# Token-major sum of squares for the first norm, full-height low part of the filter weights, and alternating PSUM tags for the FFN projections

A Trainium2 kernel in Tile, reviewed for correctness before it was run.

## The reference

~~~python
import math
import jax, jax.numpy as jnp
from jax import lax
import numpy as np
D_MODEL = 2048
BATCH = 1
SEQ = 512
DEPTH = 1
D_MIX = D_MODEL
D_A = D_MIX // 2
D_B = D_MIX - D_A
N_HEADS_A = 8
HD_A = D_A // N_HEADS_A
N_GROUPS_B = 8
CHUNK = 128
CONV_W = 3
EMB_DIM = 33
N_BANDS = (EMB_DIM - 1) // 2
FILTER_ORDER = 64
DECAY_TARGET = 1e-2
FAST_DECAY_PCT = 0.3
SLOW_DECAY_PCT = 1.5
D_FF = 5504
D_IN = 2 * D_A + 3 * D_B
EPS = 1e-6
kernel_name = "hybrid_sgu_hyena_convglu_encoder"
def rms_norm(x, g):
    xf = x.astype(jnp.float32)
    y = xf * lax.rsqrt(jnp.mean(xf * xf, axis=-1, keepdims=True) + EPS)
    return (y * g.astype(jnp.float32)).astype(x.dtype)
def dwconv3(x, w, b):
    xp = jnp.pad(x, ((0, 0), (1, 1), (0, 0)))
    return xp[:, :-2] * w[0] + xp[:, 1:-1] * w[1] + xp[:, 2:] * w[2] + b
def positional_features(L):
    t = jnp.linspace(0.0, 1.0, L, dtype=jnp.float32)[:, None]
    w = (2.0 * math.pi / L) * jnp.arange(L, dtype=jnp.float32)[:, None]
    f = jnp.linspace(1e-4, N_BANDS - 1, N_BANDS, dtype=jnp.float32)[None]
    z = jnp.concatenate([t, jnp.cos(f * w), -jnp.sin(f * w)], axis=-1)
    return z, t
def hyena_filter(L, w1, b1, w2, b2, w3, b3, freq, wout):
    f32 = jnp.float32
    z, t = positional_features(L)
    fr = freq.astype(f32)
    h = jnp.sin(fr * (z @ w1.astype(f32) + b1.astype(f32)))
    h = jnp.sin(fr * (h @ w2.astype(f32) + b2.astype(f32)))
    h = jnp.sin(fr * (h @ w3.astype(f32) + b3.astype(f32)))
    h = h @ wout.astype(f32)
    max_decay = math.log(DECAY_TARGET) / FAST_DECAY_PCT
    min_decay = math.log(DECAY_TARGET) / SLOW_DECAY_PCT
    deltas = jnp.abs(jnp.linspace(min_decay, max_decay, D_B, dtype=f32))
    window = jnp.exp(-t * jnp.concatenate([deltas, deltas])[None])
    h = h * window
    h_fwd, h_bwd = h[:, :D_B], h[:, D_B:]
    k = jnp.concatenate([h_fwd, jnp.zeros((1, D_B), f32), h_bwd[:0:-1]], axis=0)
    l1 = jnp.sum(jnp.abs(k), axis=0, keepdims=True)
    return k / (l1 + EPS)
def bidir_long_conv(v, k):
    L = v.shape[1]
    V = jnp.fft.rfft(v.astype(jnp.float32), n=2 * L, axis=1)
    K = jnp.fft.rfft(k, n=2 * L, axis=0)
    return jnp.fft.irfft(V * K[None], n=2 * L, axis=1)[:, :L]
def setup_inputs(seed: int = 0) -> dict:
    key = jax.random.key(seed)
    ks = jax.random.split(key, 32)
    def nrm(k, shape, scale):
        return jax.random.normal(k, shape, jnp.float32) * scale
    def gain(k, shape):
        return 1.0 + 0.02 * jax.random.normal(k, shape, jnp.float32)
    Dp = DEPTH
    return {
        "x": nrm(ks[0], (BATCH, SEQ, D_MODEL), 1.0),
        "norm1_g": gain(ks[1], (Dp, D_MODEL)),
        "w_in": nrm(ks[2], (Dp, D_MODEL, D_IN), D_MODEL ** -0.5),
        "sgu_norm_g": gain(ks[3], (Dp, D_A)),
        "sgu_w": nrm(ks[4], (Dp, N_HEADS_A, CHUNK, CHUNK), CHUNK ** -0.5),
        "sgu_b": gain(ks[5], (Dp, N_HEADS_A, CHUNK)),
        "hy_conv_w": nrm(ks[6], (Dp, CONV_W, 3 * D_B), CONV_W ** -0.5),
        "hy_conv_b": nrm(ks[7], (Dp, 3 * D_B), 0.02),
        "hy_f_w1": nrm(ks[8], (Dp, EMB_DIM, FILTER_ORDER), EMB_DIM ** -0.5),
        "hy_f_b1": nrm(ks[9], (Dp, FILTER_ORDER), 0.1),
        "hy_f_w2": nrm(ks[10], (Dp, FILTER_ORDER, FILTER_ORDER), FILTER_ORDER ** -0.5),
        "hy_f_b2": nrm(ks[11], (Dp, FILTER_ORDER), 0.1),
        "hy_f_w3": nrm(ks[12], (Dp, FILTER_ORDER, FILTER_ORDER), FILTER_ORDER ** -0.5),
        "hy_f_b3": nrm(ks[13], (Dp, FILTER_ORDER), 0.1),
        "hy_f_freq": gain(ks[14], (Dp, FILTER_ORDER)),
        "hy_f_wout": nrm(ks[15], (Dp, FILTER_ORDER, 2 * D_B), FILTER_ORDER ** -0.5),
        "hy_d_skip": nrm(ks[16], (Dp, D_B), 1.0),
        "outnorm_a_g": gain(ks[17], (Dp, D_A)),
        "outnorm_b_g": gain(ks[18], (Dp, D_B)),
        "w_out": nrm(ks[19], (Dp, D_MIX, D_MODEL), D_MIX ** -0.5),
        "norm2_g": gain(ks[20], (Dp, D_MODEL)),
        "ffn_w_up": nrm(ks[21], (Dp, D_MODEL, 2 * D_FF), D_MODEL ** -0.5),
        "ffn_dw_w": nrm(ks[22], (Dp, CONV_W, D_FF), CONV_W ** -0.5),
        "ffn_dw_b": nrm(ks[23], (Dp, D_FF), 0.02),
        "ffn_w_down": nrm(ks[24], (Dp, D_FF, D_MODEL), D_FF ** -0.5),
        "final_g": gain(ks[25], (D_MODEL,)),
    }
def reference(x, norm1_g, w_in, sgu_norm_g, sgu_w, sgu_b, hy_conv_w, hy_conv_b,
              hy_f_w1, hy_f_b1, hy_f_w2, hy_f_b2, hy_f_w3, hy_f_b3, hy_f_freq,
              hy_f_wout, hy_d_skip, outnorm_a_g, outnorm_b_g, w_out, norm2_g,
              ffn_w_up, ffn_dw_w, ffn_dw_b, ffn_w_down, final_g):
    B, L, _ = x.shape
    n_chunks = L // CHUNK
    for l in range(DEPTH):
        h = rms_norm(x, norm1_g[l])
        p = h @ w_in[l]
        a_u = p[..., :D_A]
        a_v = p[..., D_A:2 * D_A]
        b_in = p[..., 2 * D_A:]
        zu = jax.nn.gelu(a_u, approximate=False)
        zv = rms_norm(jax.nn.gelu(a_v, approximate=False), sgu_norm_g[l])
        zv = zv.reshape(B, n_chunks, CHUNK, N_HEADS_A, HD_A)
        s = jnp.einsum('hij,bcjhd->bcihd', sgu_w[l], zv)
        s = s + sgu_b[l].T[None, None, :, :, None]
        y_a = zu * s.reshape(B, L, D_A)
        b_c = dwconv3(b_in, hy_conv_w[l], hy_conv_b[l])
        bx0 = b_c[..., :D_B]
        bx1 = b_c[..., D_B:2 * D_B]
        bv = b_c[..., 2 * D_B:]
        k = hyena_filter(L, hy_f_w1[l], hy_f_b1[l], hy_f_w2[l], hy_f_b2[l],
                         hy_f_w3[l], hy_f_b3[l], hy_f_freq[l], hy_f_wout[l])
        u = bv * bx1
        yc = bidir_long_conv(u, k).astype(x.dtype) + u * hy_d_skip[l]
        y_b = bx0 * yc
        merged = jnp.concatenate([rms_norm(y_a, outnorm_a_g[l]),
                                  rms_norm(y_b, outnorm_b_g[l])], axis=-1)
        x = x + merged @ w_out[l]
        h = rms_norm(x, norm2_g[l])
        gv = h @ ffn_w_up[l]
        g = dwconv3(gv[..., :D_FF], ffn_dw_w[l], ffn_dw_b[l])
        val = gv[..., D_FF:]
        x = x + (jax.nn.gelu(g, approximate=False) * val) @ ffn_w_down[l]
    return rms_norm(x, final_g)
_first_inputs = setup_inputs
def setup_inputs(seed=0):
    import zlib
    import numpy as np
    out = dict(_first_inputs(seed))
    spreads = {}
    factors = {'sgu_norm_g': 7.714,
     'sgu_b': 7.231,
     'hy_conv_b': 2.989,
     'hy_f_b1': 7.845,
     'hy_f_b2': 7.543,
     'hy_f_b3': 5.288,
     'hy_f_freq': 8.0,
     'outnorm_a_g': 5.229,
     'outnorm_b_g': 5.114,
     'norm2_g': 4.725,
     'ffn_dw_b': 6.721,
     'final_g': 2.728}
    for name, (base, spread) in spreads.items():
        noise = np.random.default_rng([zlib.crc32(name.encode()), seed]).standard_normal(out[name].shape)
        drawn = base * np.exp(spread * noise) if base else spread * noise
        out[name] = __import__('jax').numpy.asarray(drawn.astype(out[name].dtype))
    for name, factor in factors.items():
        out[name] = (out[name] * factor).astype(out[name].dtype)
    return out
_narrow_inputs = setup_inputs
def setup_inputs(seed=0):
    out = dict(_narrow_inputs(seed))
    wider = {'sgu_norm_g': 4.72, 'sgu_b': 4.7, 'outnorm_a_g': 3.3, 'outnorm_b_g': 3.33, 'final_g': 3.07}
    for name, times in wider.items():
        mean = out[name].mean()
        out[name] = (mean + times * (out[name] - mean)).astype(out[name].dtype)
    return out
_drawn_inputs = setup_inputs
def setup_inputs(seed=0):
    import zlib
    import numpy as np
    out = dict(_drawn_inputs(seed))
    spreads = {}
    factors = {}
    for name, (base, spread) in spreads.items():
        noise = np.random.default_rng([zlib.crc32(name.encode()), seed]).standard_normal(out[name].shape)
        drawn = base * np.exp(spread * noise) if base else spread * noise
        out[name] = __import__('jax').numpy.asarray(drawn.astype(out[name].dtype))
    for name, factor in factors.items():
        out[name] = (out[name] * factor).astype(out[name].dtype)
    return out
~~~

## The kernel before

This version passed the check below.

Parts that the change does not touch are left out, as marked.

~~~python
import math
from contextlib import ExitStack
from itertools import chain
import numpy as np
import concourse.bass as bass
import concourse.tile as tile
from concourse import mybir
from concourse.masks import make_identity
from concourse._compat import with_exitstack
F32 = mybir.dt.float32
F32R = mybir.dt.float32r
AF = mybir.ActivationFunctionType
ALU = mybir.AluOpType
P = 128
D = 2048
L = 512
NT = L // P
KD = D // P
DA = 1024
CB = 1024
DFF = 5504
NFF = DFF // P
EMB = 33
FO = 64
EPS = 1e-6
NH = 8
CC = 256
NCC = CB // CC
TWO_PI = 2.0 * math.pi
# ... lines 30 to 32 left out
MAGIC = 1.5 * 2.0**23
PI_F = 3.1415925
@with_exitstack
def encoder_kernel(ctx: ExitStack, tc: tile.TileContext, a: dict, out: bass.AP):
    nc = tc.nc
    ACT, DVE, POOL, PE, SP = nc.scalar, nc.vector, nc.gpsimd, nc.tensor, nc.sync
    def f32(ap):
        return ap.bitcast(F32)
    def pool(name, side=None, space=None, stack=None):
# ... lines 42 to 46 left out
        return (stack or ctx).enter_context(tc.tile_pool(**kw))
    psum = pool("psum", space=bass.MemoryType.PSUM)
    def bank(name):
        return psum.tile([P, 512], F32, tag="mm", name=name, bufs=4)
    def sbank(name):
        return psum.tile([P, 512], F32, tag="sd", name=name, bufs=4)
# ... lines 53 to 59 left out
    plan = []
    def plan_proj(src, c0, nf):
        plan.extend((src, k0, 2, c0, nf * P) for k0 in range(0, KD, 2))
    def plan_down(gi):
# ... lines 64 to 91 left out
    def load_raw(key):
        src, k0, nk, c0, n = key
        raw = wp.tile([P, 2, 512], F32, tag="raw", name="raw", bufs=3)
# ... lines 95 to 100 left out
        return raw
    def exact_pair(hi, lo, src, eng=DVE):
        ACT.copy(hi, src)
        eng.tensor_tensor(lo, src, f32(hi), ALU.subtract)
# ... lines 105 to 108 left out
    def split_to(n):
        while st_["split"] < min(n, len(plan)):
# ... lines 111 to 114 left out
            hi = wp.tile([P, 2, 512], F32R, tag="hi", name="hi", bufs=3)
            lo = wp.tile([P, 2, 512], F32R, tag="lo", name="lo", bufs=3)
# ... lines 117 to 140 left out
    hH = Apool.tile([P, KD, L], F32R, name="hH")
    hL = Apool.tile([P, KD, L], F32R, name="hL")
    xs = ExitStack()
    xpool = pool("x", side="right", stack=xs)
    NCOL = a["cols"].shape[1]
    cols1 = const.tile([P, KD + 4], F32, name="cols1")
    ACT.dma_start(cols1, a["cols"][:, : KD + 4])
    fcol = cols1[:, KD:]
    cols = const.tile([P, NCOL], F32, name="cols")
# ... lines 150 to 154 left out
    xq = [xpool.tile([P, 4, L], F32, tag="xq", name="xq", bufs=4) for _ in range(4)]
    def load_x(k, n):
        SP.dma_start(xq[k // 4][:, k % 4 : k % 4 + n, :], a["xT"][:, k : k + n, :])
    load_x(0, 1)
    dma_to(1)
# ... lines 160 to 167 left out
    ident = const.tile([P, P], F32, name="ident")
    make_identity(nc, ident)
    ones = const.tile([P, P], F32, name="ones")
    DVE.memset(ones, 1.0)
    nhalf = const.tile([P, 1], F32, name="nhalf")
    DVE.memset(nhalf, -0.5)
    early = const.tile([P, 1], F32, name="early")
    ACT.activation(early, nhalf, AF.Square)
    left = ExitStack()
    ylp = pool("yl", stack=left)
    def yl(name, dt=F32):
        return ylp.tile([P, L], dt, tag="yl", name=name, bufs=8)
    def rsqrt(r, ss, n):
        DVE.tensor_scalar(r, ss, 1.0 / n, EPS, ALU.mult, ALU.add)
        POOL.tensor_tensor(r, r, nhalf.broadcast_to(list(r.shape)), ALU.pow)
    def rms_col(acc, n, name):
        nt = acc.shape[-1] // P
        o = sbank("mc")
        for t in range(nt):
            PE.matmul(o[:, t : t + 1], acc[:, t * P : (t + 1) * P], ones[:, 0:1], start=True, stop=True)
        r = const.tile([P, NT], F32, tag="rc", name=name, bufs=3)
        rsqrt(r[:, :nt], o[:, :nt], n)
        return r
    def row_of(r, name, nt=NT):
        o = sbank("mr")
        for t in range(nt):
            PE.matmul(o[:, t * P : (t + 1) * P], r[:, t : t + 1].broadcast_to([P, P]), ident, start=True, stop=True)
        row = const.tile([P, L], F32, tag="rb", name=name, bufs=2)
        ACT.copy(row[:, : nt * P], o[:, : nt * P])
        return row
    def square_into(acc, src, tmp, first, eng=None):
        if first:
            ACT.activation(acc, src, AF.Square)
        else:
            ACT.activation(tmp, src, AF.Square)
            (eng or POOL).tensor_tensor(acc, acc, tmp, ALU.add)
    def split_scaled(h, l, src, g):
        ACT.activation(h, src, AF.Copy, scale=g)
        DVE.scalar_tensor_tensor(l, src, g, f32(h), ALU.mult, ALU.subtract)
    acc1 = const.tile([P, L], F32, tag="acc", name="acc1", bufs=1)
    def split_x(k, n):
        for k in range(k, k + n):
            split_scaled(hH[:, k, :], hL[:, k, :], xq[k // 4][:, k % 4, :], col("norm1", k))
    def square_x(k, n):
        for k in range(k, k + n):
            sq = xpool.tile([P, L], F32, tag="sq", name="sq", bufs=4)
            square_into(acc1, xq[k // 4][:, k % 4, :], sq, k == 0)
    khat_d = dram.tile([NCC, P, 4 * 2 * CC], F32, name="khat_d")
    rl1 = const.tile([P, CB // P], F32, name="rl1")
    fs = ExitStack()
    fm = pool("mlp", stack=fs)
    zw = fm.tile([EMB, L + FO], F32, name="zw")
    ACT.dma_start(zw, a["zw"])
    zT, fw1 = zw[:, :L], zw[:, L:]
    fw2 = fm.tile([FO, 3 * FO], F32, name="fw2")
    ACT.dma_start(fw2, a["fw2"])
    hcur = [zT]
    def mlp_mm(i):
        hp = sbank("hp")
        n = FO if i < 2 else P
        w = (fw1, fw2[:, :FO], fw2[:, FO:])[i]
        PE.matmul(hp[:n, :], w, hcur[-1], start=True, stop=True)
        return hp[:n, :]
    def mlp_sin(hp, i):
        n_ = hp.shape[0]
        s = fm.tile([P, L], F32, tag="s", name="s", bufs=1)[:n_, :]
        DVE.tensor_scalar(s, hp, fcol[:n_, i : i + 1], fcol[:n_, 3:4], ALU.add, ALU.mult)
        n = fm.tile([P, L], F32, tag="n", name="n", bufs=1)[:n_, :]
        DVE.tensor_scalar(n, s, 1.0 / TWO_PI, MAGIC, ALU.mult, ALU.add)
        DVE.tensor_scalar(n, n, MAGIC, None, ALU.subtract)
        for c in (C1, C2, C3):
            DVE.scalar_tensor_tensor(s, n, -c, s, ALU.mult, ALU.add)
        DVE.tensor_scalar(s, s, PI_F, -PI_F, ALU.min, ALU.max)
        h = fm.tile([P, L], F32, tag="h", name="h", bufs=1)[:n_, :]
        ACT.activation(h, s, AF.Sin)
        hcur.append(h)
    h3 = fm.tile([P, L], F32R, name="h3")
    h0 = fm.tile([P, P], F32R, name="h0")
    def mlp_out():
        h = hcur[-1]
        t = fm.tile([P, L], F32R, name="h3t")
        ACT.copy(t, h)
        ACT.copy(h3[:FO, :], h[:FO, :])
        DVE.tensor_tensor(h3[FO:, :], h[FO:, :], f32(t[FO:, :]), ALU.subtract)
        DVE.tensor_copy(h0, f32(h3[:, :P]))
        DVE.tensor_scalar(h0[:, 0:1], f32(h0[:, 0:1]), 0.0, None, ALU.mult)
    def load_pair(H, Lo, raw, src, eng=ACT):
        eng.dma_start(raw, src)
        return lambda: exact_pair(H, Lo, raw)
    def forward_mm(cs, tab, rH, rL):
        Hs, Ls = tab
        res = []
        for half in range(2):
            o = sbank("fw")
            ov = o.rearrange("p (m c) -> p m c", m=2)
            for m in range(2):
                r = 2 * half + m
                mm3(ov[:, m, :], Hs[:, r, cs, :], Ls[:, r, cs, :], rH[:, r, :], rL[:, r, :], True, True)
            res.append(o)
        return res
    def butterfly(G, U, T):
        DVE.tensor_tensor(G[:, 0, :, 0, :], U[:, :, 0, :], U[:, :, 1, :], ALU.add)
        DVE.tensor_tensor(G[:, 1, :, 0, :], U[:, :, 0, :], U[:, :, 1, :], ALU.subtract)
        DVE.tensor_tensor(G[:, 0, 0, 1, :], T[:, 0, 0, :], T[:, 1, 1, :], ALU.subtract)
        DVE.tensor_tensor(G[:, 0, 1, 1, :], T[:, 1, 0, :], T[:, 0, 1, :], ALU.add)
        DVE.tensor_tensor(G[:, 1, 0, 1, :], T[:, 0, 0, :], T[:, 1, 1, :], ALU.add)
        DVE.tensor_tensor(G[:, 1, 1, 1, :], T[:, 1, 0, :], T[:, 0, 1, :], ALU.subtract)
    tabH = fm.tile([P, 4, 2, P], F32R, name="tabH")
    tabL = fm.tile([P, 4, 2, P], F32R, name="tabL")
    tab_pair = load_pair(tabH, tabL, fm.tile([P, 4, 2, P], F32, name="traw"), a["fwd"], SP)
    SP.dma_start(cols, a["cols"])
    def filter_pieces(tab):
        fp = fm
        def load(c):
            wr = fp.tile([P, 2, CC], F32, tag="wr", name="wr", bufs=2)
            ACT.dma_start(wr, a["wout"][:, :, c * CC : (c + 1) * CC])
            win = fp.tile([P, NT, CC], F32, tag="win", name="win", bufs=1)
            ACT.dma_start(win, a["win"][:, :, c * CC : (c + 1) * CC])
            return wr, win
        def split_w(wr):
            wH = fp.tile([P, 2, CC], F32R, tag="wH", name="wH", bufs=1)
            wL = fp.tile([FO, 2, CC], F32R, tag="wL", name="wL", bufs=1)
            ACT.copy(wH, wr)
            DVE.tensor_tensor(wL, wr[:FO], f32(wH[:FO]), ALU.subtract)
            return wH, wL
        def norm(c, ab):
            lp = sbank("lp")
            for i in range(2):
                PE.matmul(lp[:, i : i + 1], ab[:, i * P : (i + 1) * P], ones[:, 0:1], start=True, stop=True)
            rr = rl1[:, 2 * c : 2 * c + 2]
            DVE.tensor_scalar(rr, lp[:, 0:2], EPS, None, ALU.add)
            DVE.reciprocal(rr, rr)
            DVE.tensor_scalar(rr, rr, 1.0 / 512.0, None, ALU.mult)
        wr, win = load(0)
        yield
        wH, wL = split_w(wr)
        ab = None
        yield
        fp = pool("filt", stack=fs)
        for c in range(NCC):
            hh = []
            for d in range(2):
                h = fp.tile([P, NT, CC], F32, tag=f"h{d}", name=f"h{d}", bufs=1)
                for half in range(2):
                    o = sbank("fh")
                    ov = o.rearrange("p (m c) -> p m c", m=2)
                    for m in range(2):
                        tt = half * 2 + m
                        lh = h0 if d == 1 and tt == 0 else h3[:, tt * P : (tt + 1) * P]
                        PE.matmul(ov[:, m, :], lh, wH[:, d, :], start=True, stop=False)
                        PE.matmul(ov[:, m, :], lh[:FO], wL[:, d, :], start=False, stop=True)
                    hs = slice(half * 2, half * 2 + 2)
                    DVE.tensor_tensor(h[:, hs, :], ov, win[:, hs, :], ALU.mult)
                hh.append(h)
            if c + 1 < NCC:
                fp, keep_fp = fm, fp
                wr, win = load(c + 1)
                fp = keep_fp
            kout = fp.tile([P, 2, 2, 2, CC], F32, tag="kh", name="kh", bufs=1)
            U = fp.tile([P, 2, 2, CC], F32, tag="U", name="U", bufs=1)
            T = fp.tile([P, 2, 2, CC], F32, tag="T", name="T", bufs=1)
            def part(op):
                s = fp.tile([P, NT, CC], F32, tag="t", name="ksum", bufs=2)
                POOL.tensor_tensor(s, hh[0], hh[1], op)
                sH = fp.tile([P, NT, CC], F32R, tag="kH", name="kH", bufs=1)
                sL = fp.tile([P, NT, CC], F32R, tag="kL", name="kL", bufs=1)
                exact_pair(sH, sL, s)
                return sH, sL
            def combine(cs, b):
                od = fp.tile([P, 512], F32, tag="od", name="od", bufs=1)
                ACT.copy(od, b[1])
                DVE.tensor_tensor(U[:, cs].rearrange("p m c -> p (m c)"), b[0], od, ALU.add)
                DVE.tensor_tensor(T[:, cs, 0, :], b[0][:, :CC], od[:, :CC], ALU.subtract)
            def turned(cs, tab, rH, rL):
                for o, r in zip(xs_, (1, 3)):
                    mm3(o[:, cs * CC : (cs + 1) * CC], tab[0][:, r, cs, :], tab[1][:, r, cs, :],
                        rH[:, r, :], rL[:, r, :], True, True)
            pr = part(ALU.add)
            yield
# ... lines 347 to 350 left out
            b0 = forward_mm(0, tab, *pr)
            xs_ = [sbank("fx") for _ in range(2)]
            turned(1, tab, *pr)
            yield
            combine(0, b0)
            pr = part(ALU.subtract)
            if c + 1 < NCC:
                fp, keep_fp = fm, fp
                wH, wL = split_w(wr)
                fp = keep_fp
            yield
            yield
# ... lines 363 to 365 left out
            for d in range(2):
                m = fp.tile([P, NT, CC], F32, tag="t", name="mag", bufs=2)
                ACT.activation(m, hh[d], AF.Abs)
                mag.append(m)
            yield
            od = fp.tile([P, 512], F32, tag="od", name="od", bufs=1)
            ACT.copy(od, xs_[1])
            DVE.tensor_tensor(
                T[:, :, 1, :], xs_[0].rearrange("p (s c) -> p s c", s=2), od.rearrange("p (s c) -> p s c", s=2),
                ALU.subtract,
            )
            combine(1, b1)
            POOL.tensor_tensor(mag[0], mag[0], mag[1], ALU.add)
            yield
            butterfly(kout, U, T)
            SP.dma_start(khat_d[c], kout.rearrange("p i s m c -> p (i s m c)"))
            ab = fp.tile([P, CC], F32, tag="ab", name="ab", bufs=1)
            DVE.tensor_reduce(ab, mag[0].rearrange("p t c -> p c t"), mybir.AxisListType.X, ALU.add)
        yield
        norm(NCC - 1, ab)
    def projA(src, c0, nf, done, rhs=None):
        ps = [bank("pa") for _ in range(nf)]
        for k0 in range(0, KD, 2):
            hi, lo = next_unit((src, k0, 2, c0, nf * P))
            for kk in range(2):
                k = k0 + kk
                bh, bl = rhs(k) if rhs else (hH[:, k, :], hL[:, k, :])
                for f in range(nf):
                    fs_ = slice(f * P, (f + 1) * P)
                    mm3(ps[f], hi[:, kk, fs_], lo[:, kk, fs_], bh, bl, k == 0, k == KD - 1)
                if k == KD - 1:
                    done(ps)
                yield
    au = []
    def gate_a(ps):
        es = []
        for o in ps:
            e = yl("au")
            DVE.tensor_tensor(e, o, r1, ALU.mult)
            es.append(e)
        for e in es:
            ACT.activation(e, e, AF.Gelu)
        au.extend(es)
    yps = []
    def ut(name, dt=F32, shape=None):
        return yps[0].tile(shape or [P, L], dt, tag="u", name=name, bufs=8)
    def xt(name, dt=F32, shape=None):
        return yps[0].tile(shape or [P, L], dt, tag="xb", name=name, bufs=8)
    gv = [[None] * 2 for _ in range(NT)]
    ssv = const.tile([P, NT, 2], F32, name="ssv")
    def projB(g):
        ps = [bank("pv") for _ in range(NT)]
        for k0 in range(0, KD, 2):
            hi, lo = next_unit((w_in, k0, 2, DA + g * 512, 512))
            for kk in range(2):
                k = k0 + kk
                for t in range(NT):
                    ts_ = slice(t * P, (t + 1) * P)
                    mm3(ps[t], hH[:, k, ts_], hL[:, k, ts_], hi[:, kk, :], lo[:, kk, :], k == 0, k == KD - 1)
                if k == KD - 1:
                    for t in range(NT):
                        gv[t][g] = ut("gv")
                        ACT.activation(gv[t][g], ps[t], AF.Gelu, scale=r1c[:, t : t + 1])
                    for t in range(NT):
                        sq = mp.tile([P, 512], F32, tag="t0", name="sq", bufs=3)
                        ACT.activation(sq, gv[t][g], AF.Square, accum_out=ssv[:, t, g : g + 1])
                yield
    hy = (lambda i: ("cw", i), lambda i: ("cw", 24 + i), lambda i: ("cw", 48 + i), lambda i: ("cb", i))
# ... lines 434 to 438 left out
    def conv3(pl, ps, r, names, fb, to=None):
        w0, w1, w2_, b = (lambda i, n=n: col(*n(fb + i)) for n in names)
        es = []
        for o in ps:
            e = pl.tile([P, L], F32, tag="ev", name="ev", bufs=4)
            if to:
                DVE.tensor_tensor(eo(e), pairs(o), pairs(r), ALU.mult)
            else:
                DVE.tensor_tensor(e, o, r, ALU.mult)
            es.append(e)
        for f, e in enumerate(es):
            d = to(f) if to else pl.tile([P, L], F32, tag="cv", name="cv", bufs=2)
            ACT.activation(d, e, AF.Identity, bias=b(f), scale=w1(f))
            if to:
                moves = ((P, L, 0, w0), (1, P, 3 * P, w0), (0, 3 * P, P, w2_), (3 * P, L - 1, 1, w2_))
            else:
                moves = ((1, L, 0, w0), (0, L - 1, 1, w2_))
            for a_, z_, from_, w in moves:
# ... lines 457 to 459 left out
    def passing(name):
        return lambda f: mp.tile([P, L], F32, tag="cv", name=name, bufs=2)
    def take_x1(ps):
        n = len(ug)
        for f, cv in conv3(mp, ps, r1, hy, 8 + n, lambda f: ut("u")):
            ug.append(cv)
    def take_v(g):
        def take(ps):
            for f, cv in conv3(mp, ps, r1, hy, 16 + g * 4, passing("v")):
                t = ug[g * 4 + f]
                POOL.tensor_tensor(t, t, cv, ALU.mult)
        return take
    def take_x0(ps):
        for f, cv in conv3(mp, ps, r1, hy, len(x0), lambda f: xt("x0")):
            x0.append(cv)
    main = chain(
        projA(w_in, 0, 4, gate_a), projA(w_in, 512, 4, gate_a), projB(0), projB(1),
# ... lines 477 to 481 left out
    def go_to(n):
        while pos[0] < n:
            next(main)
            pos[0] += 1
    fgen = filter_pieces((tabH, tabL))
    split_x(0, 1)
    split_to(1)
    split_x(1, 1)
    go_to(1)
    hp = mlp_mm(0)
    split_x(2, 2)
    mlp_sin(hp, 0)
    square_x(0, 2)
    go_to(2)
    split_x(4, 2)
    square_x(2, 2)
    go_to(3)
    split_x(6, 2)
    square_x(4, 2)
    go_to(4)
    split_x(8, 2)
    go_to(5)
    hp = mlp_mm(1)
    mlp_sin(hp, 1)
    square_x(6, 2)
    go_to(6)
    split_x(10, 2)
    next(fgen)
    go_to(7)
    split_x(12, 2)
    square_x(8, 2)
    go_to(8)
    hp = mlp_mm(2)
    mlp_sin(hp, 2)
    split_x(14, 2)
    square_x(10, 2)
    tab_pair()
    go_to(9)
    square_x(12, 2)
    next(fgen)
    go_to(10)
    mlp_out()
    square_x(14, 2)
    xs.close()
    n = 12
    go_to(n)
    r1c = rms_col(acc1, D, "r1c")
    while next(fgen, 0) is None:
        n += 1
        go_to(n)
        if n == 14:
            r1 = row_of(r1c, "r1")
    assert n < 47, n
    fs.close()
    yps.append(pool("y", stack=left))
    yp = yps[0]
    ms = ExitStack()
    mp = pool("mix", side="right", stack=ms)
    go_to(47)
    sb = mp.tile([P, NH, P], F32, name="sb")
# ... lines 542 to 544 left out
    w2 = mp.tile([P, NH, 2, P], F32R, name="w2")
    go_to(49)
    raw = wp.tile([P, NH, P], F32, tag="raw", name="raw", bufs=3)
    ACT.dma_start(raw, a["sguT"])
    go_to(51)
    exact_pair(w2[:, :, 0, :], w2[:, :, 1, :], raw)
    go_to(64)
    yh = []
    ya_l = []
    def sgu_pieces():
        rv = const.tile([P, NT], F32, name="rv")
        DVE.tensor_tensor(rv, ssv[:, :, 0], ssv[:, :, 1], ALU.add)
        rsqrt(rv, rv, DA)
        acc_a = const.tile([P, L], F32, tag="acc", name="acc_a", bufs=1)
        def zsplit(h):
            zs = gv_of(h)
            zH = xt("zH", F32R, [P, NT, P])
            zL = xt("zL", F32R, [P, NT, P])
            for t in range(NT):
                ACT.activation(zH[:, t, :], zs[t], AF.Copy, scale=rv[:, t : t + 1])
            for t in range(NT):
                DVE.scalar_tensor_tensor(
                    zL[:, t, :], zs[t], rv[:, t : t + 1], f32(zH[:, t, :]), ALU.mult, ALU.subtract
                )
            return zH, zL
        def gv_of(h):
            return [gv[t][h // 4][:, (h % 4) * P : (h % 4 + 1) * P] for t in range(NT)]
        z = [zsplit(0)]
        yield
        for h in range(NH):
            if h + 1 < NH:
                z.append(zsplit(h + 1))
            zH, zL = z[h]
            obs = []
            for half in range(2):
                o = sbank("sg")
                for j in range(2):
                    t = half * 2 + j
                    dst = o[:, j * 256 : (j + 1) * 256]
                    PE.matmul(dst, zH[:, t, :], w2[:, h, :, :], start=True, stop=False)
                    PE.matmul(dst, zL[:, t, :], w2[:, h, :, :], start=False, stop=True)
                obs.append(o.rearrange("p (t w i) -> p t w i", t=2, w=2))
            st = mp.tile([P, NT, P], F32, tag="t0", name="st", bufs=3)
            for half in range(2):
                tl = mp.tile([P, 2, P], F32, tag="tl", name="tl", bufs=2)
                ACT.copy(tl, obs[half][:, :, 1, :])
                DVE.tensor_tensor(st[:, half * 2 : half * 2 + 2, :], obs[half][:, :, 0, :], tl, ALU.add)
            sbb = sb[:, h, :].unsqueeze(1).broadcast_to([P, NT, P])
            DVE.scalar_tensor_tensor(st, st, col("sgu", h), sbb, ALU.mult, ALU.add)
            ya = au[h]
            POOL.tensor_tensor(ya, ya, st.rearrange("p t i -> p (t i)"), ALU.mult)
            sq = mp.tile([P, 512], F32, tag="t0", name="sq", bufs=3)
# ... lines 597 to 603 left out
        for h in range(NH):
            ya = mp.tile([P, L], F32, tag="t0", name="yan", bufs=3)
            DVE.tensor_tensor(ya, au[h], ra, ALU.mult)
            H = yp.tile([P, L], F32R, tag="yh", name="yh", bufs=8)
# ... lines 608 to 626 left out
    tabH = tabp.tile([P, 4, 2, P], F32R, name="tabH")
    tabL = tabp.tile([P, 4, 2, P], F32R, name="tabL")
    invH = tabp.tile([P, 8, CC], F32R, name="invH")
    invL = tabp.tile([P, 8, CC], F32R, name="invL")
# ... lines 631 to 635 left out
    ):
        split = load_pair(H, Lo, wp.tile(list(H.shape), F32, tag="raw", name="raw", bufs=3), src)
# ... lines 638 to 646 left out
    xacc = kp.tile([P, KD, L], F32, name="xacc")
# ... lines 648 to 650 left out
    def out_group(half, q, ys, done):
        ps = [(sbank if half and q % 2 else bank)("po") for _ in range(4)]
        for k0 in range(0, 8, 2):
            hi, lo = next_unit((w_out, half * 8 + k0, 2, q * 512, 512))
            for kk in range(2):
# ... lines 656 to 661 left out
                yield
    def done_a(q, ps):
        for f, o in enumerate(ps):
            ACT.copy(xacc[:, 4 * q + f, :], o)
    def quad(tag):
        return dp.tile([P, 2, 2, CC], F32, tag=tag, name=tag, bufs=1)
    def flat(ap):
        return ap.rearrange("p m c -> p (m c)")
    def spl(name):
        return dp.tile([P, 4, CC], F32R, tag="spl", name=name, bufs=4)
    yb = {}
    acc_b = const.tile([P, L], F32, tag="acc", name="acc_b", bufs=1)
    conv = {}
    def load_kh(c):
        kh = dp.tile([P, 2, 2, 2 * CC], F32, tag="kh", name="kh", bufs=1)
# ... lines 677 to 690 left out
    def products(c):
        bs = conv[c].pop("b")
        G = dp.tile([P, 2, 2, 2, CC], F32, tag="G", name="G", bufs=1)
        U, T = quad("U"), quad("T")
# ... lines 695 to 717 left out
    def spectra(c, par):
        G, U, T = conv[c]["Y"]
# ... lines 720 to 787 left out
    def h2_tiles(pl, q):
        return pl.tile([P, 4, L], F32R, name=f"h2H{q}"), pl.tile([P, 4, L], F32R, name=f"h2L{q}")
    h2 = []
    def done_b(q, ps):
        ts_ = []
        for f, o in enumerate(ps):
            t = bo.tile([P, L], F32, tag="ev", name="tb", bufs=4)
            DVE.tensor_tensor(t, o, rbs[0], ALU.mult)
            ts_.append(t)
        for f, t in enumerate(ts_):
            x_ = xacc[:, 4 * q + f, :]
# ... lines 799 to 801 left out
    def load_res():
        q = len(res)
        t = bo.tile([P, 4, L], F32, tag="res", name="res", bufs=1)
        SP.dma_start(t, a["xT"][:, 4 * q : 4 * q + 4, :])
        res.append(t)
    def norm2(q):
        H, Lo = h2[q]
        if q == 0:
            ss2s.append(const.tile([P, L], F32, tag="acc", name="ss2", bufs=1))
        ss2 = ss2s[0]
        for f in range(4):
            k = 4 * q + f
            split_scaled(H[:, f, :], Lo[:, f, :], xacc[:, k, :], col("norm2", k))
            sq = (bo if q < 3 else A3).tile([P, L], F32, tag="ev", name="sq2", bufs=4 if q < 3 else 2)
            square_into(ss2, xacc[:, k, :], sq, k == 0)
    ybk = lambda k: yb[k]
    main = chain(*[out_group(1, q, ybk, done_b) for q in range(4)])
# ... lines 819 to 830 left out
    A2 = pool("A2", side="right", stack=a2s)
    h2.append(h2_tiles(A2, 0))
    load_res()
    go_to(5)
    rbc.append(rms_col(acc_b, 1024, "rbc"))
    go_to(7)
    rbs.append(row_of(rbc[0], "rbb"))
    for q in range(1, 4):
        go_to(8 * q + 2)
        load_res()
        norm2(q - 1)
        if q < 3:
            h2.append(h2_tiles(A2, q))
    go_to(32)
    left.close()
    A3 = pool("A3", side="right", stack=a2s)
    h2.append(h2_tiles(A3, 3))
    fst = ExitStack()
    ff = pool("ffn", stack=fst)
    fw = (lambda i: ("fw", i), lambda i: ("fw", NFF + i), lambda i: ("fw", 2 * NFF + i), lambda i: ("fb", i))
    act, gates = {}, {}
    def hk(k):
        H, Lo = h2[k // 4]
        return H[:, k % 4, :], Lo[:, k % 4, :]
    def gate(gi):
        j0, nf = groups[gi]
        def take(ps):
            gg = []
            for f, cv in conv3(ff, ps, r2[0], fw, j0):
                g_ = ff.tile([P, L], F32, tag="gg", name="gg", bufs=5)
                ACT.activation(g_, cv, AF.Gelu)
                POOL.tensor_tensor(g_, g_, r2[0], ALU.mult)
                gg.append(g_)
            gates[gi] = gg
        return projA(w_up, j0 * P, nf, take, hk)
    def value(gi):
        j0, nf = groups[gi]
        def take(ps):
            aH = ff.tile([P, 4, L], F32R, tag="aH", name="aH", bufs=2)
            aL = ff.tile([P, 4, L], F32R, tag="aL", name="aL", bufs=2)
            gg = gates.pop(gi)
            for f, o in enumerate(ps):
                DVE.tensor_tensor(gg[f], gg[f], o, ALU.mult)
            for f in range(nf):
                exact_pair(aH[:, f, :], aL[:, f, :], gg[f])
            act[gi] = (aH, aL)
        return projA(w_up, DFF + j0 * P, nf, take, hk)
    def down(gi):
        j0, nf = groups[gi]
        aH, aL = act.pop(gi)
        for q in range(4):
            ps = [sbank("pd") for _ in range(4)]
            for k0 in range(0, nf, 2):
                nk = min(2, nf - k0)
                hi, lo = next_unit((w_dn, j0 + k0, nk, q * 512, 512))
                for kk in range(nk):
                    k = k0 + kk
                    for f in range(4):
                        fs_ = slice(f * P, (f + 1) * P)
                        mm3(ps[f], hi[:, kk, fs_], lo[:, kk, fs_], aH[:, k, :], aL[:, k, :], k == 0, k == nf - 1)
                if k0 + nk == nf:
                    for f, o in enumerate(ps):
                        x_ = xacc[:, 4 * q + f, :]
                        DVE.tensor_tensor(x_, x_, o, ALU.add)
                yield
    r2 = []
    for kind, gi in ffn_order:
        if kind == "gate":
            g = gate(gi)
            if gi == 0:
                for n, _ in enumerate(g):
                    if n == 1:
                        norm2(3)
                    if n == 9:
                        r2c = rms_col(ss2s[0], D, "r2c")
                    if n == 11:
                        r2.append(row_of(r2c, "r2"))
            else:
                drain(g)
        elif kind == "value":
# ... lines 911 to 915 left out
    lp_ = pool("last", side="right", stack=tail)
    j0, nf = groups[last]
    lH = lp_.tile([P, nf, D], F32R, name="lH")
    lL = lp_.tile([P, nf, D], F32R, name="lL")
    def last_weights():
        for q in range(4):
            for k0 in range(0, nf, 2):
                nk = min(2, nf - k0)
                raw = load_raw((w_dn, j0 + k0, nk, q * 512, 512))
                cs = slice(q * 512, (q + 1) * 512)
                exact_pair(lH[:, k0 : k0 + nk, cs], lL[:, k0 : k0 + nk, cs], raw[:, :nk, :])
                yield
    lw = last_weights()
# ... lines 929 to 931 left out
    aH, aL = act.pop(last)
    ov = out.rearrange("(k p) t -> p k t", p=P)
    HW = L // 2
    def scale(d, hs, row, eng):
        x_ = xacc[:, d, hs]
        if eng is POOL:
            ACT.activation(x_, x_, AF.Copy, scale=col("final", d))
            POOL.tensor_tensor(x_, x_, row[:, :HW], ALU.mult)
        else:
            DVE.scalar_tensor_tensor(x_, x_, col("final", d), row[:, :HW], ALU.mult, ALU.mult)
        if d < 2 or d % 2:
            e = d if d < 2 else d - 1
            SP.dma_start(ov[:, e : d + 1, hs], xacc[:, e : d + 1, hs])
    nt = HW // P
    def rms3():
        ms_ = [sbank("ms") for _ in range(nt)]
        def add(sq, first, final):
            for t in range(nt):
                PE.matmul(
                    ms_[t][:, 0:1], sq[:, t * P : (t + 1) * P], ones[:, 0:1], start=first, stop=final
                )
        def close():
            r = const.tile([P, NT], F32, tag="rc", name="r3c", bufs=3)
# ... lines 955 to 959 left out
    for th in range(2):
        hs = slice(th * HW, (th + 1) * HW)
        accs = [lp_.tile([P, HW], F32, tag=f"ss{i}", name=f"ss{i}", bufs=2) for i in range(2)]
        sqs = []
        for d in range(KD):
# ... lines 965 to 975 left out
            sq = lp_.tile([P, HW], F32, tag="sq", name="sq3", bufs=6)
            if d < KD - 4 or not th:
                square_into(accs[d % 2], x_, sq, d < 2, (POOL, DVE)[d % 2])
            else:
                ACT.activation(sq, x_, AF.Square)
                sqs.append(sq)
            if th and d == 2:
                add, close = rms3()
                add(accs0[0], True, False)
                add(accs0[1], False, True)
                r3c = close()
            if th and d == 4:
# ... lines 988 to 991 left out
        accs0 = accs
    for i, sq in enumerate(sqs):
        add(sq, False, i == len(sqs) - 1)
    r3c = close()
    row = row_of(r3c, "r3", HW // P)
    for d in range(KD):
        scale(d, slice(HW, L), row, POOL if d % 3 == 2 else DVE)
    tail.close()
    fst.close()
    keep.close()
def shape_constants():
    perm = np.concatenate([np.arange(r, L, 4) for r in range(4)])
    nb = (EMB - 1) // 2
    t = np.linspace(0.0, 1.0, L, dtype=np.float32)[:, None]
    w = (np.float32(2.0 * math.pi / L) * np.arange(L, dtype=np.float32))[:, None]
    f = np.linspace(1e-4, nb - 1, nb, dtype=np.float32)[None]
    fw = f * w
    z = np.concatenate([t, np.cos(fw), -np.sin(fw)], axis=-1).astype(np.float32)
    zT = np.ascontiguousarray(z[perm].T)
    lo, hi = math.log(1e-2) / 1.5, math.log(1e-2) / 0.3
    deltas = np.abs(np.linspace(lo, hi, CB, dtype=np.float32))
    win = np.exp(-t * deltas[None]).astype(np.float32)[perm]
    win = np.ascontiguousarray(win.reshape(NT, P, CB).transpose(1, 0, 2))
    i = np.arange(P)
    step = 2.0 * math.pi / 2048.0
    m, r, f = np.meshgrid(i, np.arange(4), i, indexing="ij")
    ang = ((2 * f + 1) * (4 * m + r)) % 2048 * step
    fwd = np.stack([np.cos(ang), np.sin(ang)], axis=2).astype(np.float32)
    f, e, kt, q, m = np.meshgrid(i, np.arange(2), np.arange(2), np.arange(2), i, indexing="ij")
    ang = (((2 * (f + 256 * kt) + 1) * (4 * m + 2 * q + e)) % 2048 * step).reshape(P, 2, 2, 256)
    inv = np.stack([np.cos(ang), np.sin(ang)], axis=2).astype(np.float32).reshape(P, 8, 256)
    return {"zT": zT, "win": win, "fwd": np.ascontiguousarray(fwd), "inv": np.ascontiguousarray(inv)}
_VECS = [
    ("norm1", "norm1_g"), ("norm2", "norm2_g"), ("sgu", "sgu_norm_g"), ("oa", "outnorm_a_g"),
# ... lines 1026 to 1028 left out
_SIZES = {
    "norm1": D, "norm2": D, "sgu": DA, "oa": DA, "ob": CB, "dskip": CB, "cb": 3 * CB, "cw": 9 * CB,
    "fb": DFF, "fw": 3 * DFF, "final": D,
}
COLS = {}
_o = 0
for _n, _ in _VECS:
    COLS[_n] = (_o, _SIZES[_n] // P)
    _o += _SIZES[_n] // P + (4 if _n == "norm1" else 0)
_INS = [
    "w_in", "sgu_b", "w_out", "ffn_w_up", "ffn_w_down",
]
def laid_out(inputs, zT):
    g = {n: np.ascontiguousarray(inputs[n]) for n in _INS}
    x = np.asarray(inputs["x"])[0]
    g["xT"] = np.ascontiguousarray(x.T.reshape(KD, P, L).transpose(1, 0, 2))
    cols = [np.asarray(inputs[n]).reshape(-1, P).T for _, n in _VECS]
    mlp = [np.tile(np.asarray(inputs[n])[0], 2)[:, None] for n in ("hy_f_b1", "hy_f_b2", "hy_f_b3", "hy_f_freq")]
    g["cols"] = np.ascontiguousarray(np.concatenate(cols[:1] + mlp + cols[1:], axis=1))
    w = {n: np.asarray(inputs["hy_f_" + n])[0] for n in ("w1", "w2", "w3", "wout")}
    g["zw"] = np.ascontiguousarray(np.concatenate([zT, w["w1"]], axis=1))
    g["fw2"] = np.ascontiguousarray(np.concatenate([w["w2"], w["w3"], w["w3"]], axis=1))
    g["wout"] = np.ascontiguousarray(np.tile(w["wout"].reshape(FO, 2, CB), (2, 1, 1)))
    g["sguT"] = np.ascontiguousarray(np.asarray(inputs["sgu_w"])[0].transpose(2, 0, 1))
    return g
def kernel(**inputs):
    import concourse.bacc as _bacc
    from concourse.bass_utils import run_bass_kernel_spmd as _run
    nc = _bacc.Bacc("TRN2", target_bir_lowering=False, num_devices=1)
    arrays, aps = {}, {}
    tables = shape_constants()
    given = laid_out(inputs, tables.pop("zT"))
    given.update(tables)
    for name, v in given.items():
        arrays[f"in_{name}"] = v
        aps[name] = nc.dram_tensor(f"in_{name}", v.shape, mybir.dt.from_np(v.dtype), kind="ExternalInput").ap()
    out = nc.dram_tensor("out_0", (D, L), F32, kind="ExternalOutput").ap()
    with tile.TileContext(nc) as tc:
        encoder_kernel(tc, aps, out)
    r = _run(nc, [arrays], core_ids=[0])
    return np.ascontiguousarray(r.results[0]["out_0"].T)[None]
~~~

## The change

The first RMS norm's sum of squares moves to a token-major copy of x (`xN`), where ScalarE squares each half row and sums it through `accum_out`. That removes the POOL adds and the cross-partition matmuls. The filter's low weight part becomes 128 rows, so it multiplies both halves of the split hidden state. In the FFN, the gate, value and down products take four PSUM banks alternately from the two tags, so one group can accumulate while the previous one is evacuated.

~~~diff
--- before.py
+++ after.py
@@ -203,16 +203,22 @@
             (eng or POOL).tensor_tensor(acc, acc, tmp, ALU.add)
     def split_scaled(h, l, src, g):
         ACT.activation(h, src, AF.Copy, scale=g)
         DVE.scalar_tensor_tensor(l, src, g, f32(h), ALU.mult, ALU.subtract)
-    acc1 = const.tile([P, L], F32, tag="acc", name="acc1", bufs=1)
+    ss1 = const.tile([P, NT, 2], F32, name="ss1")
     def split_x(k, n):
         for k in range(k, k + n):
             split_scaled(hH[:, k, :], hL[:, k, :], xq[k // 4][:, k % 4, :], col("norm1", k))
-    def square_x(k, n):
-        for k in range(k, k + n):
-            sq = xpool.tile([P, L], F32, tag="sq", name="sq", bufs=4)
-            square_into(acc1, xq[k // 4][:, k % 4, :], sq, k == 0)
+    xn, sq_at = [], [0]
+    def load_xn(n):
+        for i in range(len(xn), n):
+            xn.append(xpool.tile([P, D // 2], F32, tag="xn", name="xn", bufs=2))
+            ACT.dma_start(xn[i], a["xN"][:, i // 2, i % 2 * (D // 2) : (i % 2 + 1) * (D // 2)])
+    def square_x(n):
+        for i in range(sq_at[0], n):
+            ACT.activation(xn[i], xn[i], AF.Square, accum_out=ss1[:, i // 2, i % 2 : i % 2 + 1])
+            load_xn(min(i + 3, 2 * NT))
+        sq_at[0] = n
     khat_d = dram.tile([NCC, P, 4 * 2 * CC], F32, name="khat_d")
     rl1 = const.tile([P, CB // P], F32, name="rl1")
     fs = ExitStack()
     fm = pool("mlp", stack=fs)
@@ -285,11 +291,10 @@
             ACT.dma_start(win, a["win"][:, :, c * CC : (c + 1) * CC])
             return wr, win
         def split_w(wr):
             wH = fp.tile([P, 2, CC], F32R, tag="wH", name="wH", bufs=1)
-            wL = fp.tile([FO, 2, CC], F32R, tag="wL", name="wL", bufs=1)
-            ACT.copy(wH, wr)
-            DVE.tensor_tensor(wL, wr[:FO], f32(wH[:FO]), ALU.subtract)
+            wL = fp.tile([P, 2, CC], F32R, tag="wL", name="wL", bufs=1)
+            exact_pair(wH, wL, wr)
             return wH, wL
         def norm(c, ab):
             lp = sbank("lp")
             for i in range(2):
@@ -314,9 +319,9 @@
                     for m in range(2):
                         tt = half * 2 + m
                         lh = h0 if d == 1 and tt == 0 else h3[:, tt * P : (tt + 1) * P]
                         PE.matmul(ov[:, m, :], lh, wH[:, d, :], start=True, stop=False)
-                        PE.matmul(ov[:, m, :], lh[:FO], wL[:, d, :], start=False, stop=True)
+                        PE.matmul(ov[:, m, :], lh, wL[:, d, :], start=False, stop=True)
                     hs = slice(half * 2, half * 2 + 2)
                     DVE.tensor_tensor(h[:, hs, :], ov, win[:, hs, :], ALU.mult)
                 hh.append(h)
             if c + 1 < NCC:
@@ -383,9 +388,9 @@
             DVE.tensor_reduce(ab, mag[0].rearrange("p t c -> p c t"), mybir.AxisListType.X, ALU.add)
         yield
         norm(NCC - 1, ab)
     def projA(src, c0, nf, done, rhs=None):
-        ps = [bank("pa") for _ in range(nf)]
+        ps = four("pa", nf) if rhs else [bank("pa") for _ in range(nf)]
         for k0 in range(0, KD, 2):
             hi, lo = next_unit((src, k0, 2, c0, nf * P))
             for kk in range(2):
                 k = k0 + kk
@@ -490,43 +495,44 @@
     go_to(1)
     hp = mlp_mm(0)
     split_x(2, 2)
     mlp_sin(hp, 0)
-    square_x(0, 2)
     go_to(2)
     split_x(4, 2)
-    square_x(2, 2)
     go_to(3)
     split_x(6, 2)
-    square_x(4, 2)
     go_to(4)
     split_x(8, 2)
+    load_xn(2)
     go_to(5)
+    square_x(1)
     hp = mlp_mm(1)
     mlp_sin(hp, 1)
-    square_x(6, 2)
     go_to(6)
     split_x(10, 2)
+    square_x(2)
     next(fgen)
     go_to(7)
     split_x(12, 2)
-    square_x(8, 2)
+    square_x(3)
     go_to(8)
     hp = mlp_mm(2)
     mlp_sin(hp, 2)
     split_x(14, 2)
-    square_x(10, 2)
+    square_x(4)
     tab_pair()
     go_to(9)
-    square_x(12, 2)
+    square_x(6)
     next(fgen)
     go_to(10)
     mlp_out()
-    square_x(14, 2)
+    square_x(2 * NT)
     xs.close()
     n = 12
     go_to(n)
-    r1c = rms_col(acc1, D, "r1c")
+    DVE.tensor_tensor(ss1[:, :, 0], ss1[:, :, 0], ss1[:, :, 1], ALU.add)
+    r1c = const.tile([P, NT], F32, tag="rc", name="r1c", bufs=3)
+    rsqrt(r1c, ss1[:, :, 0], D)
     while next(fgen, 0) is None:
         n += 1
         go_to(n)
         if n == 14:
@@ -848,8 +854,12 @@
     fst = ExitStack()
     ff = pool("ffn", stack=fst)
     fw = (lambda i: ("fw", i), lambda i: ("fw", NFF + i), lambda i: ("fw", 2 * NFF + i), lambda i: ("fb", i))
     act, gates = {}, {}
+    turn_ = [0]
+    def four(name, n=4):
+        turn_[0] += 1
+        return [(bank, sbank)[turn_[0] % 2](name) for _ in range(n)]
     def hk(k):
         H, Lo = h2[k // 4]
         return H[:, k % 4, :], Lo[:, k % 4, :]
     def gate(gi):
@@ -878,9 +888,9 @@
     def down(gi):
         j0, nf = groups[gi]
         aH, aL = act.pop(gi)
         for q in range(4):
-            ps = [sbank("pd") for _ in range(4)]
+            ps = four("pd")
             for k0 in range(0, nf, 2):
                 nk = min(2, nf - k0)
                 hi, lo = next_unit((w_dn, j0 + k0, nk, q * 512, 512))
                 for kk in range(nk):
@@ -1040,8 +1050,9 @@
 ]
 def laid_out(inputs, zT):
     g = {n: np.ascontiguousarray(inputs[n]) for n in _INS}
     x = np.asarray(inputs["x"])[0]
+    g["xN"] = np.ascontiguousarray(x.reshape(NT, P, D).transpose(1, 0, 2))
     g["xT"] = np.ascontiguousarray(x.T.reshape(KD, P, L).transpose(1, 0, 2))
     cols = [np.asarray(inputs[n]).reshape(-1, P).T for _, n in _VECS]
     mlp = [np.tile(np.asarray(inputs[n])[0], 2)[:, None] for n in ("hy_f_b1", "hy_f_b2", "hy_f_b3", "hy_f_freq")]
     g["cols"] = np.ascontiguousarray(np.concatenate(cols[:1] + mlp + cols[1:], axis=1))
~~~

## The check

The check is the build for the chip, then a run in the instruction-level simulator with its race detector on. The run must end, and the outputs must be finite and agree with the reference within bounds. The ways it can end:

A. it passes
B. a data race: two accesses to the same memory (SBUF, PSUM or DRAM) that nothing orders, a PSUM bank conflict among them
C. a semaphore race: a wait that different increments can meet, or an increment or clear that is not ordered with a wait and can change what the wait sees
D. deadlock or hang: instructions wait on each other for ever, whether the build finds the cycle, the simulator stops, or the run times out
E. NaN or inf turns up in an output or on the way
F. wrong values: finite, but they differ from the reference by more than the check allows
G. a read of memory that was never written or still holds another tile's data, or an access out of bounds
H. the build refuses the kernel: no space, an operand or instruction that the hardware rules do not allow, or a check of the builder such as low-precision accumulation
I. the chip stops the program with an error

## The review, before the run

**PSUM tags in the FFN (highest risk).** `bank` is tag "mm" with `bufs=4` and `sbank` is tag "sd" with `bufs=4`. A [P, 512] F32 tile fills one 2 KiB bank. The Trainium skill's page "PSUM — Partial Sum Buffer" gives eight banks per partition, so the two tags use them all and nothing is spare.

`four` starts from `turn_ = [0]`, increments first, then indexes `(bank, sbank)[turn_[0] % 2]`. The first call therefore gives index 1, which is `sbank`. `projA` evaluates `four("pa", nf) if rhs else ...`, and only the FFN passes `rhs`. The first caller must be gate 0, because a value pops `gates` and a down pops `act`. Gate 0 used "mm" before; it now holds "sd".

While gate 0 is open, its driver also asks for "sd" tiles:
- At `n == 9`, `r2c = rms_col(ss2s[0], D, "r2c")` takes `sbank("mc")`.
- At `n == 11`, `row_of(r2c, "r2")` takes `sbank("mr")`.

With `nf = 4`, the four "pa" tiles are first written at k = 0 and occupy all four "sd" slots. They are read only in `take(ps)` at k = 15, by `conv3(ff, ps, r2[0], fw, j0)`. Its first step there is `DVE.tensor_tensor(e, o, r, ALU.mult)` with r = `r2[0]`.

The cycle is as follows. "mc" needs a slot that a "pa" tile holds. The "pa" tile is released only after the multiply by `r2[0]`. `r2[0]` is copied from "mr", which needs `r2c`, which is computed from "mc". Reordering by the scheduler cannot break this, and free "mm" slots do not serve tag "sd". The older `out_group` "po" tiles in "sd" do drain, but that only lets gate 0 take the slots.

The escape is `groups[0]` having only three blocks, which leaves one slot for "mc" and then "mr". The definition of `groups` is not shown. NFF = 5504 / 128 = 43 = 10·4 + 3, so there is one short group if the rest have four. The handling `nk = min(2, nf - k0)` in `last_weights` suggests the short group is the last one, so gate 0 very likely has four.

**Later FFN steps.** Gate, value and four downs make six calls, so parity holds. After gate 0, each consumer of a group needs only SBUF data already on its way, so no second cycle appears.

**`four` defined after `projA`.** The `projA` calls shown without `rhs` never evaluate it, and gate 0 runs after the definition. Safe.

**`xn` ring.** `bufs=2`, eight halves. `load_xn(2)` fills 0 and 1. `square_x` squares i, then loads up to i + 3, so tile i + 2 reuses the slot of tile i after its last use. The call sequence 1, 2, 3, 4, 6, 8 covers every half once, before `xs.close()`. The in-place Square and the following DMA are ordered by Tile.

**Layout.** `xN[p, t, d] = x[128t + p, d]`, so `ss1[p, t, half]` sums token 128t + p. That is the layout `rms_col` gave to `r1c`, and what projB's `scale=r1c[:, t : t + 1]` and `row_of` expect. All eight `ss1` entries are written before the add. `accum_out` follows the existing `ssv` use.

**Space.** Two 4 KiB `xn` tiles replace four 2 KiB `sq` tiles. `ss1` adds 32 bytes. `wL` already took its 2 KiB on all partitions. The "acc" tag keeps later users.

**Filter low part.** `wout` is tiled twice along rows, and `h3` holds the high rows then the low rows. The full product adds the missing hL·wL term, and the second half of `wL` is written by `exact_pair`. Each accumulation group closes before the next `start=True` in that bank. Numerics improve slightly.

The place that deserves the least trust is the tag choice in `four` for gate 0, against the two `sbank` requests made inside it.

Chances: A 13%, B 1%, C 0.5%, D 81%, E 0.5%, F 1.5%, G 0.5%, H 1.5%, I 0.5%.

Forecast: D.

## The result

The version deadlocked.

~~~text
DeadlockException: Deadlock detected!
Tile mc_5783 (needed by I-5784, InstMatmult from kernel.py::187) is waiting for a slot of tag 'sd' of pool 'psum' (bufs=4); all of that tag's slots are held by pa_5609, pa_5610, pa_5611, pa_5612.
Tile hi_6216 (needed by I-6218, InstTensorCopy from kernel.py::103) is waiting for a slot of tag 'hi' (without tag= or offset=, a tile's tag is its name) of pool 'wp' (bufs=3); all of that tag's slots are held by hi_6108, hi_6138, hi_6186.
Tile raw_6280 (needed by I-6281, InstDMACopy from kernel.py::100) is waiting for a slot of tag 'raw' (without tag= or offset=, a tile's tag is its name) of pool 'wp' (bufs=3); all of that tag's slots are held by raw_6190, raw_6220, raw_6250.
If the tiles on a line above must be live at the same time, raise bufs= for their tag or give some of them another tag.
  line 1077, in kernel: with tile.TileContext(nc) as tc:
~~~

## The repair

A later version passed the same check. Against the failing version:

~~~diff
--- before.py
+++ after.py
@@ -849,19 +849,19 @@
             h2.append(h2_tiles(A2, q))
     go_to(32)
     left.close()
     A3 = pool("A3", side="right", stack=a2s)
     h2.append(h2_tiles(A3, 3))
     fst = ExitStack()
     ff = pool("ffn", stack=fst)
     fw = (lambda i: ("fw", i), lambda i: ("fw", NFF + i), lambda i: ("fw", 2 * NFF + i), lambda i: ("fb", i))
     act, gates = {}, {}
-    turn_ = [0]
+    turn_ = [1]
     def four(name, n=4):
         turn_[0] += 1
         return [(bank, sbank)[turn_[0] % 2](name) for _ in range(n)]
     def hk(k):
         H, Lo = h2[k // 4]
         return H[:, k % 4, :], Lo[:, k % 4, :]
     def gate(gi):
         j0, nf = groups[gi]
         def take(ps):
~~~

## Why

**The fault.** The new helper sends gate 0 to the wrong PSUM tag. `turn_ = [0]` is incremented before use, so the first `four` call evaluates `(bank, sbank)[1]`, which is `sbank`, tag "sd" with `bufs=4`. Among the FFN callers, gate 0 must come first: a value pops `gates`, a down pops `act`, and any other gate reads `r2[0]`, which is appended only while gate 0 runs. Before the change, `projA` always used `bank`, tag "mm".

**Code order.** The holders come first. Gate 0's "pa" tiles are first written by the matmuls of k = 0. The message names four holders, pa_5609 to pa_5612, so this group has four blocks and fills all of "sd".

The waiter comes later, inside the same open group. The generator yields once per k, so `n == 9` runs after the matmuls of k = 9. There, `r2c = rms_col(ss2s[0], D, "r2c")` asks for `sbank("mc")`. The message's "kernel.py::187" is the matmul in `rms_col` that first writes that tile. At `n == 11`, `row_of` would ask for "mr" from the same tag.

**The cycle.** "mc" waits for a "pa" slot. The "pa" tiles are read out by `conv3(ff, ps, r2[0], fw, j0)`, called from `done(ps)` at k = 15. Its first step multiplies each of them by `r2[0]`. That row is copied from "mr", which is a product of `r2c`, which is computed from "mc". Finishing gate 0's remaining matmuls early does not help, because the release itself needs `r2[0]`.

No other `rms_col` call in the printed code can be this waiter. `rbc` is computed before any `four` call, and `r1c` no longer uses `rms_col`.

**The other two lines.** hi_6216 and raw_6280 belong to the weight stream. Line 103 is `ACT.copy(hi, src)` in `exact_pair`. Their numbers, and those of the hi and raw tiles they wait on, are higher than 5783. They read as back-pressure: weights are prepared ahead for matmuls that cannot run. Which group's matmuls those are is not counted out here.

**The repair.** Its one changed line is `turn_ = [1]`. The first call now makes the counter 2 and picks `bank`. Gate 0 holds "mm" again, and "mc" and "mr" can take "sd" slots once the older tiles there drain. The dependence of `conv3` on `r2[0]` remains, but "mc" no longer needs anything that `conv3` releases. That removes the cycle rather than hiding it, and the repaired version passed.

The start value also flips the tag of every later `four` call; alternation itself is kept. The `xN` statistics and the 128-row `wL` are untouched by the repair and stand in the passing version, so they did not cause this.

Raising `bufs=` for "sd", as the message offers, has no room: 4 + 4 tiles of one 2 KiB bank each already fill the eight banks stated in the Trainium skill's "PSUM — Partial Sum Buffer" (not run).

**Not settled.** `groups` and `ffn_order` are left out of the printed code. The four holders show gate 0's width. The calling order rests on the two `pop` calls and on `r2` being filled inside gate 0. Whether some later step would also have blocked under the old start value was not run.

## On a chip

The build stopped, so no program reached a chip. The cycle is a real one over physical banks: with these assignments, the "mc" matmul could never start without overwriting a sum that is still needed, so a chip waiting on the same dependencies would hang. This rests on the code and on the eight banks of the skill page named above; nothing was run on a chip.

## The review in hindsight

The review named the fault and chose the right letter. The deciding step was to evaluate the first call by number: "The first call therefore gives index 1, which is `sbank`." It then listed the other "sd" requests made while that group was open, at `n == 9` and `n == 11`, and followed the release of "pa" back through `r2[0]` to "mc".

It also named an escape, a first group of three blocks, and argued from 43 = 10·4 + 3 and `nk = min(2, nf - k0)` that the short group is most likely last. The four holders in the message confirm that the first group has four blocks; they do not show where the short group is.

One weaker line is "Gate, value and four downs make six calls, so parity holds". It reasons about later steps without `ffn_order`, and no run tested it under the old start value. The forecast did not depend on it.

## What to carry to other kernels

When a change moves an accumulator to another tag or alternates between tags, work out which tag the first call gets, counting the increment before the index. Then list every other request on that tag made while the accumulator is open, helpers called in mid-loop included. If the step that releases the accumulator needs the result of such a request, and the group fills every slot of the tag, no reordering by the scheduler can help. With PSUM fully allotted, more `bufs` has no room; another tag, as here, is one way out.
